# A change to a kernel

A Trainium2 kernel in Tile. Each change is traced through the code before it is run; then its result is given, and at the end why.

## The inputs

From the reference program:

~~~python
D_MODEL = 1024
BATCH = 1
SEQ = 2048
DEPTH = 1
DEC_BATCH = 1
DEC_SEQ = 64
PAST_LEN = 512
CHUNK = 64
D_MIX = D_MODEL
SSM_WIDTH = D_MIX // 2
SSM_GROUP = 16
SSM_GROUPS = SSM_WIDTH // SSM_GROUP
SSM_STATE = 64
SSM_BLOCK = 128
ATTN_WIDTH = D_MIX - SSM_WIDTH
HEAD_DIM = 64
N_HEADS = ATTN_WIDTH // HEAD_DIM
Q_BLOCK = 128
ATTN_SCALE = HEAD_DIM ** -0.5
NORM_EPS = 1e-6
IN_WIDTH = 2 * SSM_WIDTH + 4 * ATTN_WIDTH + N_HEADS
IN_SPLITS = [SSM_WIDTH, 2 * SSM_WIDTH, 2 * SSM_WIDTH + ATTN_WIDTH, 2 * SSM_WIDTH + 2 * ATTN_WIDTH,
             2 * SSM_WIDTH + 3 * ATTN_WIDTH, 2 * SSM_WIDTH + 4 * ATTN_WIDTH]
kernel_name = 'hymba_s5_fox_stream_step'
~~~

The reference program's inputs, by name, type and shape:

~~~text
x_prompt: float32 [1, 2048, 1024]
x_sample: float32 [1, 64, 1024]
cache_k: float32 [1, 1, 512, 8, 64]
cache_v: float32 [1, 1, 512, 8, 64]
cache_logf: float32 [1, 1, 512, 8]
state_ssm_re: float32 [1, 1, 32, 64]
state_ssm_im: float32 [1, 1, 32, 64]
c_prompt: float32 [1, 1024]
c_sample: float32 [1, 1024]
w_ada: float32 [1, 1024, 3072]
b_ada: float32 [1, 3072]
norm_g: float32 [1, 1024]
w_in: float32 [1, 1024, 3080]
b_f: float32 [1, 8]
q_norm_g: float32 [1, 64]
k_norm_g: float32 [1, 64]
ssm_log_dt: float32 [1, 32]
ssm_a_re: float32 [1, 32, 64]
ssm_a_im: float32 [1, 32, 64]
ssm_b_re: float32 [1, 32, 64, 16]
ssm_b_im: float32 [1, 32, 64, 16]
ssm_c_re: float32 [1, 32, 16, 64]
ssm_c_im: float32 [1, 32, 16, 64]
ssm_d: float32 [1, 32, 16]
w_glu: float32 [1, 512, 512]
b_glu: float32 [1, 512]
w_out: float32 [1, 1024, 1024]
~~~

## The kernel

This version passes the check below. Parts that the changes do not touch are left out, as marked.

~~~python
import math
from contextlib import ExitStack, contextmanager
from types import SimpleNamespace
import concourse.bass as bass
import concourse.tile as tile
from concourse import mybir
F32 = mybir.dt.float32
F32R = mybir.dt.float32r
BF16 = mybir.dt.bfloat16
AF = mybir.ActivationFunctionType
ALU = mybir.AluOpType
AX = mybir.AxisListType
PSUM = bass.MemoryType.PSUM
DRAM = bass.MemoryType.DRAM
P = 128
D = 1024
KT = D // P
SEQ = 2048
# ... lines 19 to 21 left out
G = 32
NS = 64
PG = 16
SW = 512
# ... lines 26 to 31 left out
TC = 8
NCH = SEQ // TC
NCS = DEC // TC
CW = NCH + NCS
# ... lines 36 to 46 left out
R_S5K = (150.5, 170.75)
R_S5W = (170.75, 182)
R_S5U = (182, 200)
R_GLU = (110.25, 172.25)
R_AUP = (172.25, 200)
R_ALO = (0, 110.25)
# ... lines 53 to 58 stand in the diff
        self.segs, self.used = [], []
        self.add(segs)
        self.bufs = bufs
        self.rings = {}
    def again(self, key, shape, dtype):
        size, i, slots, made = self.rings[key]
        at, n = slots[(i - 1) % len(slots)], math.prod(shape[1:]) * 4
        if (at, n, dtype) not in made:
            made[at, n, dtype] = self.nc.alloc_sbuf_tensor_at(
                "%s_%d_%d" % (key, at, len(made)), [P, math.prod(shape[1:])], dtype, offset=SBUF + at).ap()
        return shaped(made[at, n, dtype], shape, dtype)
    def add(self, segs):
        self.segs += [[int(1024 * a), int(1024 * b)] for a, b in segs]
    def join(self):
        old, self.segs = sorted(x for x in self.segs if x[1] > x[0]), []
        for a, b in old:
            if self.segs and self.segs[-1][1] == a:
                self.segs[-1][1] = b
            else:
                self.segs.append([a, b])
    def fill(self, first, last):
        self.segs = []
        at = int(1024 * first)
        for a, b in sorted(self.used) + [(int(1024 * last), 0)]:
            if a > at:
                self.segs.append([at, a])
            at = b
    def take(self, n):
        for s in self.segs:
            if s[1] - s[0] >= n:
                s[0] += n
                self.used.append((s[0] - n, s[0]))
                return s[0] - n
        raise ValueError("region too small for %d bytes: %s" % (n, self.segs))
    def room(self, n):
        return sum((s[1] - s[0]) // n for s in self.segs)
    def ring(self, tag, size, bufs):
        self.rings.setdefault(tag, [size, 0, [], {}])[2].extend(self.take(size) for _ in range(bufs))
    def tile(self, shape, dtype, name=None, tag=None, bufs=None):
        n = math.prod(shape[1:]) * (2 if dtype == BF16 else 4)
        key = tag or name
        if key not in self.rings:
            self.ring(key, -(-n // 32) * 32, bufs or self.bufs)
        size, i, slots, made = self.rings[key]
        self.rings[key][1] += 1
        assert n <= size
        at = slots[i % len(slots)]
        if (at, n, dtype) not in made:
            made[at, n, dtype] = self.nc.alloc_sbuf_tensor_at(
                "%s_%d_%d" % (key, at, len(made)), [P, math.prod(shape[1:])], dtype, offset=SBUF + at).ap()
        return shaped(made[at, n, dtype], shape, dtype)
    def at(self, key, at, shape, dtype):
        n = math.prod(shape[1:]) * 4
        made = self.rings.setdefault(("at", key), [0, 0, [], {}])[3]
        if (at, n, dtype) not in made:
            made[at, n, dtype] = self.nc.alloc_sbuf_tensor_at(
                "%s_%d_%d" % (key, at, len(made)), [P, math.prod(shape[1:])], dtype, offset=SBUF + at).ap()
        return shaped(made[at, n, dtype], shape, dtype)
# ... lines 117 to 130 left out
class Banks:
    def __init__(self, mem, *banks):
        self.banks = [mem[b] for b in banks]
    def tile(self, shape, dtype, name=None, tag=None):
        t = self.hold()
        self.free(t)
        return shaped(t[:, :math.prod(shape[1:])], shape, dtype)
    def hold(self):
        return self.banks.pop(0)
    def free(self, t):
        self.banks.append(t)
def shaped(t, shape, dtype):
    if t.dtype != dtype:
        t = t.bitcast(dtype)
    t = t[:shape[0]]
    if len(shape) > 2:
        names = ["d%d" % i for i in range(len(shape) - 1)]
        t = t.rearrange("p (%s) -> p %s" % (" ".join(names), " ".join(names)),
                        **{m: v for m, v in zip(names, shape[1:])})
    return t
def Step(tc, a, o, ctx):
    nc = tc.nc
    nosync = mybir.DependencyInfo(mybir.DependencyClass.NoSync, mybir.DependencyReason.DATA)
    S, PL = nc.scalar, nc.gpsimd
    V, PE = Chain(tc, nc.vector, nosync), Chain(tc, nc.tensor, nosync)
    def pool(name, bufs=1, space=None, es=ctx, **kw):
        if space is not None:
            kw["space"] = space
        return es.enter_context(tc.tile_pool(name=name, bufs=bufs, **kw))
    def bc(ap, shape):
        return ap.to_broadcast(shape)
    def padd(out, x, y, op=ALU.add):
        PL.tensor_tensor(out, x, y, op=op)
    def pmul(out, x, y):
        padd(out, x, y, ALU.mult)
# ... lines 166 to 180 left out
    dram = pool("dram", 1, DRAM)
    u_d = dram.tile([TC, SW, CW], F32, name="u_d")
    q_d = dram.tile([NT, SW], F32, name="q_d")
    z_d = dram.tile([D, TC, CW], F32, name="z_d")
    ys_d = dram.tile([TC, SW, CW], F32, name="ys_d")
    ma_d = dram.tile([SW, TC, CW], F32, name="ma_d")
    ms_d = dram.tile([SW, TC, CW], F32, name="ms_d")
    gt_d = dram.tile([2, D], F32, name="gt_d")
# ... lines 189 to 195 stand in the diff
    cst = Region(nc, R_CST)
    def banks(es, name, n, w=512):
        return [pool("%s%d" % (name, i), 1, PSUM, es).tile([P, w], F32, name="%s%d" % (name, i)) for i in range(n)]
    psum = banks(ctx, "bank", 2)
    ident = cst.tile([P, P], F32, name="ident")
    PL.memset(ident, 0.0)
    PL.affine_select(out=ident, in_=ident, compare_op=ALU.not_equal, fill=1.0, base=0,
                     pattern=[[-1, P]], channel_multiplier=1)
    identr = cst.tile([P, P], F32R, name="identr")
    V.tensor_copy(identr, ident)
# ... lines 206 to 211 left out
    sel = [cst.tile([P, P], BF16, name="sel%d" % i) for i in range(4)]
# ... lines 213 to 219 left out
    kg = cst.tile([P, HD], F32, name="kg")
    qg = cst.tile([P, HD], F32, name="qg")
    bfb = cst.tile([P, H], F32, name="bfb")
    def params():
        nc.sync.dma_start(bfb, a["b_f"][0].partition_broadcast(P))
        nc.sync.dma_start(kg, a["k_norm_g"][0].partition_broadcast(P))
# ... lines 226 to 232 stand in the diff
            for h in range(2):
                PL.affine_select(out=x[:, h], in_=x[:, h], compare_op=ALU.not_equal, fill=1.0,
                                 base=-64 * h - (0 if low else -64), pattern=[[-1, P]], channel_multiplier=1)
                if row is not None:
                    y = x[:, h, :64] if low else x[:, h, 64:]
                    PL.affine_select(out=y, in_=y, compare_op=ALU.not_equal, fill=0.0, base=-64 * h - row,
                                     pattern=[[0, 64]], channel_multiplier=1)
                    y = x[:, h, 64:] if low else x[:, h, :64]
                    PL.affine_select(out=y, in_=y, compare_op=ALU.not_equal, fill=1.0, base=-64 * h - row,
                                     pattern=[[0, 64]], channel_multiplier=1)
                V.tensor_copy(sel[i][64 * h:64 * h + 64], x[64 * h:64 * h + 64, h])
        for i, sign in enumerate((1, 1, -1, -1)):
            x = tmp.tile([P, 2, 64], F32, name="tri")
            V.memset(x, 0.0)
            for h in range(2):
                PL.affine_select(out=x[:, h], in_=x[:, h], compare_op=ALU.is_ge, fill=NEG, base=64 * h * sign,
                                 pattern=[[sign, 64]], channel_multiplier=-sign)
                if i in (0, 3):
                    PL.affine_select(out=x[:, h], in_=x[:, h], compare_op=ALU.not_equal, fill=NEG,
                                     base=-64 * h - (0 if i == 0 else 63), pattern=[[0, 64]], channel_multiplier=1)
                V.tensor_copy(tri[64 * h:64 * h + 64, i], x[64 * h:64 * h + 64, h])
# ... lines 254 to 257 left out
    mcol = cst.tile([P, 52], F32, name="mcol")
    gsc = cst.tile([P, KT, 2], F32, name="gsc")
    shf = cst.tile([P, KT, 2], F32, name="shf")
# ... lines 261 to 264 left out
    def split(x, hi, lo, eh=None, el=None, keep=False):
        eh = eh or S
        if eh is V:
            V.tensor_copy(hi, x)
        else:
            i = S.copy(hi, x)
            if keep:
                tc.keep_in_program_order(i)
        if el is V:
            V.tensor_tensor(lo, x, hi, op=ALU.subtract)
        else:
            padd(lo, x, hi, ALU.subtract)
    def rsq(out, ss, n):
        V.tensor_scalar(out, ss, 1.0 / n, EPS, op0=ALU.mult, op1=ALU.add)
        PL.tensor_tensor(out, out, bc(mhalf[:out.shape[0]], list(out.shape)), op=ALU.pow)
    def table(name, *funcs):
        seen = [i for i in nc.cur_bb.bb.instructions if isinstance(i, mybir.InstActivation) and i.func in funcs]
        load = S.preload_act_table_set(name)
        for i in seen:
            tc.add_manual_dep(load.ins, i.name, nosync)
        tables.append(load.ins)
# ... lines 286 to 299 left out
    def mm3(ps, ah, al, bh, bl, first, last):
        PE.matmul(ps, ah, bh, start=first, stop=False)
        PE.matmul(ps, ah, bl, start=False, stop=False)
        PE.matmul(ps, al, bh, start=False, stop=last)
    return SimpleNamespace(**locals())
class Ada:
    def __init__(self, e):
# ... lines 307 to 314 stand in the diff
        nc.sync.dma_start(rows[8:16], a["c_sample"].rearrange("o (k p) -> (o k) p", p=P))
        nc.sync.dma_start(rows[16:24], a["norm_g"].rearrange("o (k p) -> (o k) p", p=P))
        nc.sync.dma_start(rows[24:48], a["b_ada"].rearrange("o (k p) -> (o k) p", p=P))
        nc.sync.dma_start(rows[48:52], a["b_glu"].rearrange("o (k p) -> (o k) p", p=P))
        self.brow = sb.tile([2, D], F32, name="brow")
        nc.sync.dma_start(self.brow, a["b_ada"][0, 2 * D:3 * D].partition_broadcast(2))
        pt = self.ps.tile([P, 512], F32, name="pt")
        PE.transpose(pt[:, :P], rows, e.ident)
        V.tensor_copy(e.mcol, pt[:, :52])
        V.tensor_scalar(e.hbg, e.mcol[:, 48:52], 0.5, None, op0=ALU.mult)
        th = sb.tile([P, 16], F32, name="th")
        S.activation(th, e.mcol[:, 0:16], AF.Tanh, scale=0.5)
        sg = sb.tile([P, 16], F32, name="sg")
        V.tensor_scalar(sg, th, 0.5, 0.5, op0=ALU.mult, op1=ALU.add)
        self.cT = sb.tile([P, KT, 32], F32, name="cT")
# ... lines 330 to 372 stand in the diff
            V.tensor_tensor(gt, pt[:2], self.brow[:, cs], op=ALU.add)
# ... lines 374 to 384 stand in the diff
        self.ht = Region(e.nc)
        self.hs = ([0, 512], [36, 512]), ([16, 640], [52, 576])
        self.dec = Region(e.nc, (70, 72), bufs=1)
        self.wp = Region(e.nc, R_WP)
# ... lines 389 to 398 stand in the diff
        if g == 3:
            t.append((16, DEC, 1))
        return t
    def parts(self, g):
        return tuple(self.ht.at("h%d" % i, 1024 * at, [P, KT, w], F32R) for i, (at, w) in enumerate(self.hs[g % 2]))
    def load(self, g, i0):
        e = self.e
        xs = self.normed[g, i0] = []
        for i, r, s in self.tiles(g)[i0:i0 + 2]:
            x = self.xp.tile([P, D], F32, tag="x", name="x", bufs=4)
            e.nc.sync.dma_start(x[:r], e.rows(e.x_s if s else e.x_p, i))
            xs.append((x, r))
    def scale(self, g, i0, keep=False):
        e = self.e
        for x, r in self.normed[g, i0]:
# ... lines 414 to 416 left out
            if keep:
                e.tc.keep_in_program_order(q)
            e.rsq(ss[:r], ss[:r], D)
            e.V.tensor_scalar(x[:r], x[:r], ss[:r], None, op0=ALU.mult)
    def norm(self, g, steps=False):
        e = self.e
        nc, V, S, PL, PE = e.nc, e.V, e.S, e.PL, e.PE
        self.h[g] = hi, lo = self.parts(g)
        ts = self.tiles(g)
        for i0 in range(0, len(ts), 2):
            s = ts[i0][2]
            if not steps:
                if (g, i0) not in self.normed:
                    self.load(g, i0)
                self.scale(g, i0)
            xs = self.normed.pop((g, i0))
            c0 = P * i0
            w = sum(r for _, r in xs)
            for k in range(0, KT, 2):
                pt = self.pst.tile([P, 2, 256], F32, tag="tr", name="tr")
                for k2 in range(2):
                    c = 0
# ... lines 439 to 444 stand in the diff
                                 bias=e.shf[:, k + k2, s:s + 1])
                e.split(hf[:, :, :w], hi[:, k:k + 2, c0:c0 + w], lo[:, k:k + 2, c0:c0 + w], eh=V, el=V)
# ... lines 447 to 463 stand in the diff
            for c, n in cs:
                self.e.nc.sync.dma_start(st[:, :, off:off + n],
                                         self.e.w_in[P * k0:P * k0 + 512, c:c + n].rearrange("(k p) c -> p k c", p=P))
                off += n
            w.st.append(st)
        return w
    def part(self, w):
        k = len(w.hi)
        st = w.st[k // 4]
        h, l = (self.wp.tile([P, 2, 264], F32R, tag="w" + x, name="w" + x, bufs=5) for x in ("hi", "lo"))
        self.e.split(st[:, k % 4:k % 4 + 2, :w.n], h[:, :, :w.n], l[:, :, :w.n], el=self.e.V)
        w.hi += [h[:, 0], h[:, 1]]
        w.lo += [l[:, 0], l[:, 1]]
    PARTS = [("k", 1536, 0), ("k", 1792, 256), ("v", 2048, 0), ("v", 2304, 256), ("q", 1024, 0), ("q", 1280, 256),
             ("z", 512, 0), ("z", 768, 256), ("z", 2560, 512), ("z", 2816, 768)]
    def columns(self, kind, base):
        return [(base, 256)] + ([(3072, 8)] if (kind, base) == ("k", 1536) else [])
    def blocks(self, kind, row, gs, w):
        for g in gs:
            if kind in "uz":
                for c in range(2):
                    pieces = [(0, 512)] if kind == "z" else [(0, 256), (256, 256)]
                    for t0, n in [(0, 256), (256, 320)] if g == 3 else pieces:
                        yield n // 256, g, self.channels(kind, row + P * c, slice(c * P, c * P + P), g, t0, n, w)
            else:
                for i, tile in enumerate(self.tiles(g)):
                    yield 1, g, self.natural(kind, row, g, i, tile, w)
    def channels(self, kind, row, cs, g, t0, n, w):
        e = self.e
        hi, lo = self.h[g]
        t, m = 2 * g + t0 // NCH, n // NCH
        pm = self.ps.tile([P, 512], F32, tag="mm", name="mm")
        for k in range(KT):
            e.mm3(pm[:, :n], w.hi[k][:, cs], w.lo[k][:, cs], hi[:, k, t0:t0 + n], lo[:, k, t0:t0 + n], k == 0, k == KT - 1)
            if k % 2:
                yield
        if kind == "u" and n == 256:
            x = self.ev.tile([P, 256], F32, tag="ev", name="ue", bufs=4)
# ... lines 502 to 508 stand in the diff
                         pm[:, 256:n].rearrange("p (t c) -> p t c", t=TC))
                e.nc.sync.dma_start(e.u_d[:, row:row + P, NCH:].rearrange("t p c -> p t c"),
                                    x[:, 256:n].rearrange("p (t c) -> p t c", t=TC))
            return
        e.act(x[:, :n], pm[:, :n], AF.Tanh, scale=0.5)
        yield
        e.V.scalar_tensor_tensor(x[:, :n], x[:, :n], 1.0, pm[:, :n], op0=ALU.add, op1=ALU.mult)
        e.nc.sync.dma_start(e.z_d[row:row + P, t:t + m, :NCH], x[:, :m * NCH].rearrange("p (t c) -> p t c", t=m))
        if n == 320:
            e.nc.sync.dma_start(e.z_d[row:row + P, :, NCH:], x[:, 256:n].rearrange("p (t c) -> p t c", t=TC))
    def natural(self, kind, c0, g, i, tile, w):
        e = self.e
        V, S, PE = e.V, e.S, e.PE
        hi, lo = self.h[g]
        nr, r, s = tile
        n = w.n
        pm = self.ps.tile([P, 512], F32, tag="mm", name="mm")
        t = self.ev.tile([P, 256], F32, tag="ev", name="ev", bufs=4)
        cs = slice(i * P, i * P + r)
        for k in range(KT):
            if s == 0:
                e.mm3(pm[:r, :n], hi[:, k, cs], lo[:, k, cs], w.hi[k][:, :n], w.lo[k][:, :n], k == 0, k == KT - 1)
            else:
                for j, x in enumerate((w.hi[k], w.lo[k])):
                    PE.matmul(pm[:, :n], hi[:, k, 512:640], x[:, :n], start=k == j == 0, stop=k == KT - 1 and j == 1)
            if k % 2:
                yield
        if s:
            both = self.dec.tile([P, 264], F32, name="both")
            S.copy(both[:r, :n], pm[r:, :n])
            V.tensor_tensor(both[:r, :n], both[:r, :n], pm[:r, :n], op=ALU.add)
            pm = both
        S.copy(t[:r], pm[:r, :256])
        if n > 256:
            f = e.lf[:r, 16 if s else 8 * (nr % 2) + nr // 2]
            S.copy(f, pm[:r, 256:264])
            e.padd(f, f, e.bfb[:r])
        yield
        if kind != "v":
            tv = t[:r].rearrange("p (h d) -> p h d", d=HD)
            ss = self.ev.tile([P, 4], F32, tag="qss", name="qss", bufs=4)
            sq = self.dec.tile([P, HD], BF16, name="hsq")
            for h in range(4):
                S.activation(sq[:r], tv[:, h], AF.Square, accum_out=ss[:r, h:h + 1])
            e.rsq(ss[:r], ss[:r], HD)
            yield
            gw = e.qg if kind == "q" else e.kg
            V.tensor_tensor(tv, tv, e.bc(ss[:r].unsqueeze(2), [r, 4, HD]), op=ALU.mult)
# ... lines 557 to 568 stand in the diff
            bs = list(self.blocks(kind, row, gs, w))
# ... lines 570 to 576 stand in the diff
                turns = [[0, 0], [0, 1], [1, 1], [0, 1]] if first else [list(range(len(now)))] * (KT // 2)
                for k, turn in enumerate(turns):
                    for i in turn:
                        next(now[i][2])
                    share += each
                    if k < KT // 2 - 1:
                        share = self.aside(side, share)
                if at == 0 and more:
                    nw = self.fetch(*self.columns(*stretches[j + 1][:2]))
                at += len(now)
                with self.e.tc.high_priority():
                    for _, _, b in now:
                        next(b, None)
                    if nw and not nw.hi and max(2, len(bs) - 5) <= at <= len(bs) - 2:
                        self.part(nw)
                    if nw and at == len(bs):
                        while len(nw.hi) < KT:
                            self.part(nw)
                    for _, _, b in now if kind in "kq" else ():
                        next(b, None)
                if after and (at == len(bs) or bs[at][1] != g):
                    after(g)
                share = self.aside(side, share)
                with self.e.tc.high_priority():
                    for _, _, b in now:
                        for _ in b:
                            pass
            w = nw
    @staticmethod
    def aside(side, share):
        while share >= 1:
            share -= 1
            next(side, None)
        return share
    def began(self, g):
        self.forget = g
        if not g:
            self.ev.rings["th"][2].pop()
    def logs(self):
        e = self.e
        nc, V, S, sb, lf = e.nc, e.V, e.S, self.ev, e.lf
        e.table("natural_log_exp_and_others", AF.Tanh, AF.Gelu_apprx_tanh)
        ab = sb.tile([P, 17, H], F32, tag="lab", name="lab", bufs=1)
        e.act(ab, lf, AF.Abs)
        e.act(ab, ab, AF.Exp, scale=-1.0)
        e.act(ab, ab, AF.Ln, bias=1.0)
        e.table("gelu_apprx_tanh_and_others", AF.Exp, AF.Ln, AF.Abs)
        V.scalar_tensor_tensor(lf, lf, 0.0, ab, op0=ALU.min, op1=ALU.subtract)
        lf_p, lf_s = e.o["lf_p"][0, 0], e.o["lf_s"][0, 0]
        nc.sync.dma_start(lf_p.rearrange("(f p t) h -> p f (t h)", f=2, t=TC), lf[:, :16].rearrange("p (f t) h -> p f (t h)", f=2))
        nc.sync.dma_start(e.rows(lf_s, 16), lf[:DEC, 16])
        nc.sync.dma_start(lf[:, :16], lf_p.rearrange("(t p) h -> p t h", p=P))
        cl = self.cl = sb.tile([P, 5, H], F32, tag="cl", name="cl", bufs=1)
# ... lines 630 to 632 left out
    def logf(self, ps):
        e = self.e
        V, PE, sb = e.V, e.PE, self.ev
# ... lines 636 to 641 left out
            pt = ps.tile([P, 512], F32, name="pt")
# ... lines 643 to 652 left out
class S5:
# ... lines 654 to 659 left out
        self.ps = self.pst = Banks(e.psum, 5, 6, 7, 0, 4)
        self.us = {}
    def setup(self):
        e = self.e
        nc, V, S, PL, PE, a = e.nc, e.V, e.S, e.PL, e.PE, e.a
        cp = self.cp
        sb = Region(e.nc, (R_S5K[0], R_S5U[1]))
        def tl(name, shape, p=sb):
# ... lines 668 to 696 left out
        pt = self.pst.tile([P, 512], F32, tag="tr", name="tr")
# ... lines 698 to 706 left out
        def ts(out, x, s1, s2=None, op0=ALU.mult, op1=ALU.add):
# ... lines 708 to 716 left out
        e.act(self.r8, lam, AF.Exp, scale=float(TC))
# ... lines 718 to 721 left out
        ts(kk, kk, 12582912.0, op0=ALU.add)
# ... lines 723 to 747 left out
        hs = tl("hs", [G])
        e.act(hs, ang, AF.Sin, scale=0.5)
        e.table("gelu_apprx_tanh_and_others", AF.Sin)
        yield
        cs = tl("cs", [G])
# ... lines 753 to 856 left out
    def consts(self, s):
        e = self.e
        nc, V, S, PL, PE = e.nc, e.V, e.S, e.PL, e.PE
# ... lines 860 to 866 left out
        tc, ts = (p.tile(sh, F32, tag="tmp", name="tmp", bufs=1) for p in (wk, self.up))
# ... lines 868 to 873 left out
        V.tensor_tensor(tc, ai, bi, op=ALU.mult)
        V.tensor_tensor(cv, ar, br, op=ALU.mult)
# ... lines 876 to 885 left out
        V.tensor_tensor(cv, cv, tc, op=ALU.subtract)
        btt = wk.tile([P, GS, TC, PG], F32, tag="btt", name="btt", bufs=1)
        add = lin(btt, self.b1, self.pre[:, gs, 0:TC], self.b2, self.pim[:, gs, 0:TC], [P, GS, TC, PG], ALU.add)
# ... lines 889 to 898 left out
        pt = self.pst.tile([P, 512], F32, tag="tr", name="tr")
# ... lines 900 to 904 left out
        pt = self.pst.tile([P, 512], F32, tag="tr", name="tr")
# ... lines 906 to 927 left out
    def load(self, s):
        us = self.us[s] = self.up.tile([P, GS, CW], F32, name="us", bufs=3)
        for g in range(GS):
            self.e.nc.sync.dma_start(us[:, g], self.group(self.e.u_d, GS * s + g))
    def run(self, s):
        e = self.e
        nc, V, S, PL, PE = e.nc, e.V, e.S, e.PL, e.PE
# ... lines 935 to 942 left out
        ps = []
# ... lines 944 to 984 left out
        V.tensor_tensor(aa, aa, bb, op=ALU.add)
# ... lines 986 to 988 left out
        nc, V, S, PL, PE = e.nc, e.V, e.S, e.PL, e.PE
# ... lines 990 to 1002 left out
        for _ in range(5):
# ... lines 1004 to 1029 left out
        nc, V, S, PL, PE = e.nc, e.V, e.S, e.PL, e.PE
# ... lines 1031 to 1035 left out
        pt = self.pst.tile([P, 512], F32, tag="tr", name="tr")
# ... lines 1037 to 1043 left out
class Attn:
# ... lines 1045 to 1065 left out
        self.kv, self.values, self.q, self.ready = {}, {}, {}, {}
# ... lines 1067 to 1076 left out
    def bias(self, ps):
        e = self.e
        nc, V, S, PE = e.nc, e.V, e.S, e.PE
        tmp = Region(e.nc, R_GLU)
# ... lines 1081 to 1086 left out
        pt = ps.tile([P, 512], F32, tag="tr", name="tr")
# ... lines 1088 to 1095 left out
        for h in range(2):
            V.tensor_copy(cx[:, :, 64 * h], e.bc(one[:, 0:1], [P, 21]))
            c = e.cm.rearrange("p (a b) t -> p t a b", b=2)[:, :, :, h]
            hi, lo = (cx[:, :, 64 * h + 1:64 * h + 9].rearrange("p t (a b) -> p t a b", b=2)[:, :, :, i] for i in range(2))
# ... lines 1100 to 1109 left out
        for hp, ms in enumerate(self.mq):
# ... lines 1111 to 1122 left out
    def claim(self, shape, tag, last, dtype=F32R):
# ... lines 1124 to 1135 left out
    def load(self):
        e = self.e
        nc = e.nc
        if not self.todo or len(self.loaded) == 4:
            return
        what, hp, kind = self.todo[0]
        if what == "k":
            new = kind == "n"
            if not self.can("kw" if new else "ks", 2):
                return
            nt, rows = (1, DEC) if new else (4, P)
            w = nt * rows
            t0 = 20 if new else 16 if kind == "c" else 4 * kind
            last = self.last(hp, kind)
            c = slice(hp * P, hp * P + P)
            kn = self.mem.tile([P, 4, P], F32, tag="kn", name="kn")
            if new:
                nc.sync.dma_start(kn[:rows, 0], e.k_s[:, c])
            else:
                kd, r0 = (e.ck, 0) if kind == "c" else (e.k_p, 512 * kind)
                nc.sync.dma_start(kn, kd[r0:r0 + 512, c].rearrange("(t p) c -> p t c", p=P))
            hi, lo = (self.claim([P, w], "kw" if new else "ks", last) for _ in range(2))
            self.kv[hp, kind] = hi, lo, self.kb[:, t0 * P:], nt, rows, kind
        else:
            if not self.can("qs", 2):
                return
            i = hp
            hp, qt = self.order[i]
            nt, rows = (4, P) if qt < 4 else (1, P)
            c = slice(hp * P, hp * P + P)
            kn = self.mem.tile([P, 4, P], F32, tag="kn", name="kn")
            if qt < 4:
                nc.sync.dma_start(kn, e.q_d[512 * qt:512 * qt + 512, c].rearrange("(t p) c -> p t c", p=P))
            else:
                nc.sync.dma_start(kn[:64, 0], e.q_d[SEQ:NT, c])
                nc.sync.dma_start(kn[64:128, 0], e.q_d[SEQ:NT, c])
            hi, lo = (self.claim([P, 512], "qs", i) for _ in range(2))
            self.q[i] = hi, lo
        self.loaded.append((self.unit, self.todo.pop(0), kn, nt, rows, hi, lo))
# ... lines 1175 to 1180 left out
        for kind in self.kinds(qt):
# ... lines 1182 to 1200 left out
        ps = self.twin()
# ... lines 1202 to 1213 left out
    def turned(self, late, to=None):
        e = self.e
        if self.smq and (late or self.smq[0][0] < self.unit) and self.can("sm", 1):
            _, i, nt = self.smq.pop(0)
# ... lines 1218 to 1226 left out
        _, (what, i, _), x, nt, rows, hi, lo = self.loaded.pop(0)
        pt = self.f.tile([P, 512], F32, tag="tr", name="tr") if to is None else to
# ... lines 1229 to 1237 left out
    def biases(self):
        e = self.e
        while len(self.bias_at) < len(self.jobs):
# ... lines 1241 to 1248 left out
            t0 = 20 if new else 16 if kind == "c" else 4 * kind
# ... lines 1250 to 1258 left out
    def maxima(self):
        e = self.e
        V = e.V
# ... lines 1262 to 1274 left out
        if t == pi == 0:
            self.pm = self.mem.tile([P, 4, 2, 4], F32, tag="pm", name="pm")
        qh = self.q[i][0]
        kh, kl, kb, kt, rows, kind = self.kv[hp, kinds[pi]]
        cb = self.bias_at[self.job]
        ts = slice(t * P, t * P + P)
        n = (t + 1) * P if kind == qt else (kt - 1) * P + rows
        ps = self.twin()
# ... lines 1283 to 1304 left out
        for j, (dst, lhs, rhs) in enumerate(ops):
# ... lines 1306 to 1338 left out
    def scores(self, tile, kd, t):
        e = self.e
        V, PL = e.V, e.PL
        kh, kl, kb, kt, rows, kind = self.kv[tile.hp, kd]
# ... lines 1343 to 1348 left out
        ps = self.twin()
        ops = []
        for a, b in ((kh, qh), (kl, qh), (kh, ql), (kb, sm)):
            for h in range(2):
                hs = slice(64 * h, 64 * h + 64)
# ... lines 1354 to 1377 left out
    def decoded(self, tile):
# ... lines 1379 to 1381 left out
        for kd in ("c", "n"):
            kh, kl, kb, kt, rows, kind = self.kv[tile.hp, kd]
            ps = self.twin()
            for t in range(kt):
                kc = slice(t * P, t * P + rows)
                ops = []
                for a, b in ((kh, qh), (kl, qh), (kh, ql), (kb, sm)):
                    for h in range(2):
                        hs = slice(64 * h, 64 * h + 64)
# ... lines 1391 to 1424 left out
        pt = self.f.tile([P, 512], F32, tag="tr", name="sum") if tile.qt < 4 else e.psum[0][:, P:2 * P]
# ... lines 1426 to 1449 left out
    def run(self, out):
# ... lines 1451 to 1457 left out
        self.st = 1
        e.V.strict = True
# ... lines 1460 to 1468 left out
        for at, unit in enumerate(units):
# ... lines 1470 to 1500 left out
            i, blocks, first, last = unit[0]
# ... lines 1502 to 1571 left out
        for _ in range(16):
# ... lines 1573 to 1579 left out
        e.V.strict = False
        return weights
class Glu:
# ... lines 1583 to 1585 left out
        self.steps = 2 * TC
        self.y, self.yt, self.z = {}, {}, {}
    def start(self):
# ... lines 1589 to 1591 left out
        st = []
        for k in range(0, 4, 2):
            st.append(self.wk.tile([P, 2, SW], F32, tag="wgs", name="wgs"))
# ... lines 1595 to 1597 left out
        for _ in range(3):
# ... lines 1599 to 1608 left out
    def load(self, b):
        if b < self.steps:
            t, j = divmod(b, 2)
            y = self.y[b] = self.wk.tile([P, 2, CW], F32, name="yt", bufs=6)
            self.e.nc.sync.dma_start(y, self.e.ys_d[t, 256 * j:256 * j + 256].rearrange("(k p) c -> p k c", p=P))
# ... lines 1614 to 1618 left out
    def part(self, b):
        if b < self.steps:
            hl = self.yt[b] = [self.wk.tile([P, 2, CW], F32R, name="y" + i, bufs=4) for i in "hl"]
            self.e.split(self.y[b], *hl)
    def mm(self, b):
# ... lines 1624 to 1630 left out
        for c in range(2):
            pg = self.ps.tile([P, CW], F32)
            cs = slice((2 * j + c) * P, (2 * j + c + 1) * P)
# ... lines 1634 to 1639 left out
        e.V.tensor_tensor(x, x, self.z[b], op=ALU.mult)
        e.nc.sync.dma_start(e.ms_d[256 * j:256 * j + 256, t].rearrange("(k p) c -> p k c", p=P), x)
class Out:
# ... lines 1643 to 1648 left out
        self.b, self.a, self.x, self.acc, self.tmp, self.gate = {}, {}, {}, {}, {}, {}
# ... lines 1650 to 1660 left out
    def operands(self, i):
# ... lines 1662 to 1666 left out
        e.tc.keep_in_program_order(e.V.tensor_tensor(b22, b22, b12, op=ALU.subtract))
        e.padd(b12, b12, b11, ALU.subtract)
        e.V.tensor_tensor(t2, b22, b11, op=ALU.add)
        e.padd(b21, b21, t2, ALU.subtract)
        for t, x in (("t3", b22), ("t1", b12), ("t2", t2), ("t4", b21)):
            hi = self.pre.tile([P, 256], F32R, name="ph", bufs=4)
# ... lines 1673 to 1675 left out
    def fetch(self, t, k, to=None):
        self.b[t, k] = to or tuple(self.mem.tile([P, 512], F32R, name="%s%s%d" % (x, t, k)) for x in "hl")
        for i in range(2):
            self.e.nc.sync.dma_start(self.b[t, k][i].bitcast(F32), self.e.t_d[t][k, i])
    def weights(self):
# ... lines 1681 to 1689 left out
        def part():
            st, key = late.pop(0)
            h, l = (mem.tile([P, 512], F32R, name="o%s%s%d" % ((x,) + key)) for x in "hl")
            e.tc.keep_in_program_order(e.S.copy(h, st))
            low = lambda: e.V.tensor_tensor(l, st, h, op=ALU.subtract)
            low() if self.idle() else self.lows.append(low)
            self.b[key] = h, l
        for k in range(4):
            for i, j in blocks:
# ... lines 1699 to 1709 left out
                st = mem.tile([P, 512], F32, name="ost")
# ... lines 1711 to 1769 left out
    def load(self, p, *js):
        for j in js or (0, 1):
            m = self.mem.tile([P, 4, 2 * P], F32, tag="m%d" % j, name="m%d" % j)
            self.e.nc.sync.dma_start(m, (self.e.ms_d, self.e.ma_d)[j][:, p, :NCH].rearrange("(k p) c -> p k c", p=P))
            self.a.update({(p, "a%d%d" % (i + 1, j + 1)): m[:, :, P * i:P * i + P] for i in range(2)})
# ... lines 1775 to 1786 left out
    def split(self, p, *names, keep=False):
        for name in names:
            hi, lo = (self.mem.tile([P, 4, P], F32R, tag="m" + x + name, name="m" + x) for x in "hl")
            self.e.split(self.a[p, name], hi, lo, el=self.e.V, keep=keep)
            self.a[p, name] = hi, lo
    def multiply(self, acc, a, b, first=True):
        ah, al = a
        for k in range(4):
            bh, bl = self.b[b, k]
            for q, (lhs, rhs) in enumerate(((ah, bh), (ah, bl), (al, bh))):
                self.e.PE.matmul(acc, lhs[:, k], rhs, start=first and k == q == 0, stop=k == 3 and q == 2,
                                 skip_group_check=True)
    def temp(self):
        return self.mem.tile([P, 512], F32, tag="ot", name="ot")
    def product(self, p, n):
        e = self.e
        S, V = e.S, e.V
        bank, a, b = self.PRODUCTS[n]
        first = n in (1, 5, 6)
# ... lines 1806 to 1854 left out
        for i, (lhs, rhs) in enumerate(ops):
# ... lines 1856 to 1869 left out
    def run(self, weights):
# ... lines 1871 to 1878 left out
        for _ in weights:
            pass
        self.load(2)
# ... lines 1882 to 1884 left out
        self.fetch("t3", 3, [self.mem.at("late", x, [P, 512], F32R) for x in self.mem.rings["ost"][2][:2]])
        for i, n in ((0, 1), (1, 1), (0, 0), (1, 0)):
            self.plain(i, n, 0)
        for k in range(4):
            self.fetch("t4", k, self.b["b12", k])
# ... lines 1890 to 1902 left out
        for p in range(1, 8):
# ... lines 1904 to 1922 left out
            if q:
                self.split(q, "s3", "a12")
                if q < 7:
                    self.load(q + 1)
            else:
                x = self.x[15][:, :512]
                e.V.tensor_tensor(self.tmp[p, 1], self.tmp[p, 1], self.gate[0, 0], op=ALU.mult)
                e.padd(x, x, self.tmp[p, 1])
            self.product(p, 3)
            self.product(p, 4)
def body(tc, a, o):
    with ExitStack() as top:
        e = Step(tc, a, o, top)
        low = top.enter_context(ExitStack())
        fixed = e.psum
        e.psum = e.banks(low, "low", 6) + fixed
        ip = InProj(e)
        s5 = S5(e)
# ... lines 1941 to 1977 stand in the diff
            ip.scale(3, 0, True)
            yield
            yield
            ip.scale(3, 2, True)
            yield
            for n, _ in enumerate(ip.norm(3, True)):
                if n == 3:
                    ip.load(3, 4)
                    for x in gates:
                        next(x)
                if n == 6:
                    ip.scale(3, 4, True)
# ... lines 1990 to 1993 left out
            for x in gates:
                for _ in x:
# ... lines 1996 to 1998 left out
            next(s5_setup)
            yield
        def rest():
            yield from second()
            ip.ev.rings["th"][2].append(int(1024 * R_TH))
            yield from s5_setup
            c = 0
            for n, _ in enumerate(s5.sets()):
                if n % 10 == 5 and ip.forget == 1:
                    ip.forget = n
                    ip.logs()
# ... lines 2010 to 2020 left out
            yield from ip.logf(s5.ps)
            made.append(Attn(e))
            yield
            yield from made[0].bias(s5.ps)
            made.append(Glu(e))
# ... lines 2026 to 2032 stand in the diff
                after = (lambda g: ip.get(g - 2)) if half[0] and i == 9 else None
                if not half[0] and not i:
                    after = ip.began
                ts.append((kind, base, row, half, {"v": 2, "z": 1.5}.get(kind, 1), after))
        ip.line(ts, side, w)
        n = 0
        for _ in side:
            n += 1
        if n:
            print("steps behind the projection:", n)
        at, glu = made
        low.close()
        e.psum = fixed
        with ExitStack() as es:
            at.twins = e.banks(es, "twin", 2, 1024)
            with ExitStack() as es2:
                glu.ps = Banks(e.banks(es2, "glu", 2), 0, 1)
                at.glu(glu)
            e.table("natural_log_exp_and_others", AF.Tanh, AF.Gelu_apprx_tanh)
            at.twins += e.banks(es, "twin", 1, 1024)
            weights = at.run(out)
        e.PE.strict = False
        out.ps = Banks(e.banks(top, "last", 6) + e.psum, *range(8))
# ... lines 2056 to 2063 left out
def kernel(**inputs):
# ... lines 2065 to 2069 left out
    for name in _INS:
        x = _np.ascontiguousarray(inputs[name])
        arrays[f"in_{name}_dram"] = x
        a[name] = nc.dram_tensor(f"in_{name}_dram", x.shape, mybir.dt.from_np(x.dtype), kind="ExternalInput").ap()
    for i, (name, shape) in enumerate(_OUTS):
        o[name] = nc.dram_tensor(f"out_{i}_dram", shape, F32, kind="ExternalOutput").ap()
# ... lines 2076 to 2079 left out
~~~

## The check

Each version is built for the chip and then run in the instruction-level simulator with its race detector on. The run must end, and the outputs must be finite and agree with the reference within bounds. A version can fail by a data race, a semaphore race, a deadlock, NaN or inf, wrong values, a read of memory that it has not written, or a refusal by the build. The simulator fills memory that was never written with NaN and refuses most reads of bytes that still belong to an earlier tile. Tile gives a tile its slot at its first write; tiles of one tag take their slots in the order in which the code first writes them, while other ready work may be reordered; a deadlock over slots is found when the kernel is built.

## Change 1, to the kernel above

~~~diff
--- before.py
+++ after.py
@@ -53,6 +53,8 @@
 R_PRE = (137, 150.5)
 R_CST = (200, 207.75)
 R_TH = 130.75
+R_HF = ((182.5, 194.5), (126.5, 130.5), (150.5, 166.5))
+R_MASK = (194.5, 196)
 class Region:
     def __init__(self, nc, *segs, bufs=1):
         self.nc = nc
@@ -189,7 +191,7 @@
     kd_d = dram.tile([NSET, 32 * GS * (2 * TC - 1), PG], F32, name="kd_d")
     cb_d = dram.tile([H, 21 * P], F32, name="cb_d")
     t_d = {t: dram.tile([4, 2, P, 512], F32, name=t) for t in ("t1", "t2", "t3", "t4")}
-    h_d = [[dram.tile([P, KT, 512], F32, name="h%d%d" % (g, i)) for i in range(2)] for g in range(2)]
+    h_d = [dram.tile([P, 2, KT, 256], F32, name="h%d" % g) for g in range(2)]
     def rows(ap, i):
         v = ap.rearrange("(c t) w -> t c w", t=TC)
         return v[i // 2, P * (i % 2):P * (i % 2) + P] if i < 16 else v
@@ -226,7 +228,7 @@
         nc.sync.dma_start(qg, a["q_norm_g"][0].partition_broadcast(P))
         V.tensor_scalar(qg, qg, HD ** -0.5, None, op0=ALU.mult)
     def masks():
-        tmp = Region(nc, R_S5W)
+        tmp = Region(nc, R_MASK)
         for i, (low, row) in enumerate(((True, 0), (False, None), (True, None), (False, 63))):
             x = tmp.tile([P, 2, P], F32, name="sel")
             V.memset(x, 0.0)
@@ -307,8 +309,9 @@
         nc, V, S, PL, PE, a = e.nc, e.V, e.S, e.PL, e.PE, e.a
         self.e = e
         self.sb = sb = Region(e.nc, R_S5C)
-        self.wp = Region(e.nc, (R_S5K[0], R_S5U[1] - 4), (18, 36), (54, 72), bufs=4)
-        self.ps = Banks(e.psum, 5, 6, 7)
+        self.scales = Region(e.nc, (18, 36), (54, 72), bufs=2)
+        self.wp = Region(e.nc, (R_S5K[0], R_S5U[1] - 4), bufs=2)
+        self.ps = Banks(e.psum, 6, 7)
         rows = sb.tile([P, P], F32, name="rows")
         V.memset(rows, 0.0)
         nc.sync.dma_start(rows[0:8], a["c_prompt"].rearrange("o (k p) -> (o k) p", p=P))
@@ -330,43 +333,32 @@
         V.memset(self.cT, 0.0)
         for s in range(2):
             V.tensor_tensor(self.cT[:, :, s], e.mcol[:, 8 * s:8 * s + 8], sg[:, 8 * s:8 * s + 8], op=ALU.mult)
-        self.mt = sb.tile([P, 24, 2], F32, name="mt")
+        self.sT = sb.tile([P, KT, 32], F32, name="sT")
+        V.memset(self.sT, 0.0)
         self.sel = sb.tile([P, 32], F32, name="sel")
         V.memset(self.sel, 0.0)
         for j in range(4):
             PL.affine_select(out=self.sel, in_=self.sel, compare_op=ALU.not_equal, fill=1.0, base=-32 * j,
                              pattern=[[-1, 32]], channel_multiplier=1)
-    def chunk(self, n):
-        for _ in self.steps(n):
-            pass
     def steps(self, n):
         e = self.e
         nc, V, S, PL, PE = e.nc, e.V, e.S, e.PL, e.PE
-        mt = self.mt
-        w = self.wp.tile([P, KT, 512], F32, name="wada")
+        w = (self.scales if n in (2, 3) else self.wp).tile([P, KT, 512], F32, name="wada")
         for k2 in range(2):
             x = nc.sync.dma_start(w[:, 4 * k2:4 * k2 + 4], e.w_ada[512 * k2:512 * k2 + 512, n * 512:n * 512 + 512]
                                   .rearrange("(k p) c -> p k c", p=P))
             if n > 3:
                 e.tc.keep_in_program_order(x)
         yield
-        pm = self.ps.tile([P, 512], F32, name="pm")
-        for r in range(2):
-            for j in range(4):
-                PE.matmul(pm[32 * j:32 * j + 32], self.cT[:, 4 * r + j], w[:, 4 * r + j],
-                          start=(r == 0), stop=(r == 1), skip_group_check=True)
-        ms = self.sb.tile([P, 512], F32, name="ms", bufs=2)
-        S.copy(ms, pm)
+        ms = self.fold(self.cT, lambda k: w[:, k])
         if n > 3:
             yield
+        pt = self.ps.tile([P, 512], F32, name="pt")
         if n < 4:
-            pt = self.ps.tile([P, 512], F32, name="pt")
             for i in range(4):
-                PE.transpose(pt[:, i * P:i * P + P], ms[:, i * P:i * P + P], e.ident)
-            V.tensor_reduce(mt[:, 4 * n:4 * n + 4], pt.rearrange("p (i j s) -> p i s j", i=4, s=32)[:, :, 0:2, :],
-                            axis=AX.X, op=ALU.add)
+                PE.matmul(pt[:, 2 * i:2 * i + 2], ms[:, i * P:i * P + P], self.sel[:, :2], start=True, stop=True)
+            mt = pt[:, :8].rearrange("p (i s) -> p i s", s=2)
         else:
-            pt = self.ps.tile([P, 512], F32, name="pt")
             PE.matmul(pt[:32], self.sel, ms, start=True, stop=True)
             gt = self.sb.tile([2, 512], F32, name="gt", bufs=2)
             cs = slice((n - 4) * 512, (n - 3) * 512)
@@ -374,11 +366,31 @@
             nc.sync.dma_start(e.gt_d[:, cs], gt)
         k = slice(4 * (n % 2), 4 * (n % 2) + 4)
         if n in (0, 1):
-            V.tensor_tensor(e.shf[:, k], mt[:, 4 * n:4 * n + 4], e.bc(e.mcol[:, 24:32][:, k].unsqueeze(2), [P, 4, 2]), op=ALU.add)
+            V.tensor_tensor(e.shf[:, k], mt, e.bc(e.mcol[:, 24:32][:, k].unsqueeze(2), [P, 4, 2]), op=ALU.add)
+            V.tensor_copy(self.sT[:, k, 0:1], e.shf[:, k, 0:1])
         if n in (2, 3):
-            V.tensor_tensor(e.gsc[:, k], mt[:, 4 * n:4 * n + 4], e.bc(e.mcol[:, 32:40][:, k].unsqueeze(2), [P, 4, 2]), op=ALU.add)
+            V.tensor_tensor(e.gsc[:, k], mt, e.bc(e.mcol[:, 32:40][:, k].unsqueeze(2), [P, 4, 2]), op=ALU.add)
             V.scalar_tensor_tensor(e.gsc[:, k], e.gsc[:, k], 1.0, e.bc(e.mcol[:, 16:24][:, k].unsqueeze(2), [P, 4, 2]),
                                    op0=ALU.add, op1=ALU.mult)
+    def fold(self, lhs, rhs):
+        e = self.e
+        n = rhs(0).shape[1]
+        pm = self.ps.tile([P, 512], F32, name="pm")
+        for r in range(2):
+            for j in range(4):
+                e.PE.matmul(pm[32 * j:32 * j + 32, :n], lhs[:, 4 * r + j], rhs(4 * r + j),
+                            start=(r == 0), stop=(r == 1), skip_group_check=True)
+        ms = self.sb.tile([P, 512], F32, name="ms", bufs=2)
+        e.S.copy(ms[:, :n], pm[:, :n])
+        return ms
+    def shifted(self, w):
+        e = self.e
+        ms = self.fold(self.sT, lambda k: w.st[k // 4][:, k % 4, :256])
+        pt = self.ps.tile([P, 512], F32, name="pt")
+        for c in range(2):
+            e.PE.matmul(pt[:, 2 * c:2 * c + 2], ms[:, c * P:c * P + P], self.sel[:, :2], start=True, stop=True)
+        w.bias = self.sb.tile([P, 4], F32, name="ub", bufs=2)
+        e.V.tensor_copy(w.bias, pt[:, :4])
 class InProj:
     def __init__(self, e):
         self.e = e
@@ -389,10 +401,11 @@
         self.xp = Region(e.nc, R_X, (R_S5U[1] - 4, R_S5U[1]))
         self.ev = Region(e.nc, R_EV, bufs=2)
         self.ev.ring("th", 2048, 2)
-        self.wlo = e.V
+        self.hf = Region(e.nc, *R_HF, bufs=16)
         self.ps = Banks(e.psum, 1, 2, 3)
         self.h = {}
         self.normed = {}
+        self.puts = []
         self.forget = -1
     def tiles(self, g):
         t = [(4 * g + i, P, 0) for i in range(4)]
@@ -439,6 +452,10 @@
                     for x, r in xs:
                         PE.transpose(pt[:, k2, c:c + r], x[:r, (k + k2) * P:(k + k2) * P + P], e.ident[:r, :r])
                         c += r
+                if g < 2:
+                    self.scaled(g, i0, k, pt)
+                    yield
+                    continue
                 hf = self.xp.tile([P, 2, 256], F32, tag="hf", name="hf", bufs=2)
                 for k2 in range(2):
                     S.activation(hf[:, k2, :w], pt[:, k2, :w], AF.Identity, scale=e.gsc[:, k + k2, s:s + 1],
@@ -447,17 +464,32 @@
                 if s:
                     V.tensor_copy(hi[:, k:k + 2, c0 + w:c0 + 2 * w], lo[:, k:k + 2, c0:c0 + w])
                 yield
-    def put(self, g):
-        for x, d in zip(self.h[g], self.e.h_d[g]):
-            for k in range(0, KT, 4):
-                yield self.e.nc.sync.dma_start(d[:, k:k + 4], x.bitcast(F32)[:, k:k + 4, :512])
+    def scaled(self, g, i0, k, pt):
+        e = self.e
+        ks, cs = slice(k, k + 2), slice(P * i0, P * i0 + 256)
+        hi, lo = (x[:, ks, cs] for x in self.h[g])
+        for k2 in range(2):
+            e.S.activation(hi[:, k2], pt[:, k2], AF.Identity, scale=e.gsc[:, k + k2, 0:1])
+            e.V.scalar_tensor_tensor(lo[:, k2], pt[:, k2], e.gsc[:, k + k2, 0:1], hi[:, k2], op0=ALU.mult,
+                                     op1=ALU.subtract)
+        hf = self.hf.tile([P, 2, 256], F32, name="hs")
+        e.padd(hf, hi, lo)
+        self.puts.append((e.h_d[g][:, i0 // 2, ks], hf))
+    def put(self, n):
+        for _ in range(n):
+            self.e.nc.sync.dma_start(*self.puts.pop(0))
     def get(self, g):
-        self.h[g] = self.parts(g)
+        e = self.e
+        hi, lo = self.h[g] = self.parts(g)
         for k in range(0, KT, 4):
-            for x, d in zip(self.h[g], self.e.h_d[g]):
-                self.e.nc.sync.dma_start(x.bitcast(F32)[:, k:k + 4, :512], d[:, k:k + 4])
+            for i in range(2):
+                e.nc.sync.dma_start(lo.bitcast(F32)[:, k:k + 4, 256 * i:256 * i + 256], e.h_d[g][:, i, k:k + 4])
+        for k in range(KT):
+            h, x, b = hi[:, k, :512], lo[:, k, :512], e.shf[:, k, 0:1]
+            e.S.activation(h, x.bitcast(F32), AF.Identity, bias=b)
+            e.V.scalar_tensor_tensor(x, x.bitcast(F32), b, h, op0=ALU.add, op1=ALU.subtract)
     def fetch(self, *cs):
-        w = SimpleNamespace(st=[], hi=[], lo=[], n=sum(n for _, n in cs))
+        w = SimpleNamespace(st=[], hi=[], lo=[], n=sum(n for _, n in cs), bias=None)
         for k0 in range(0, KT, 4):
             st = self.wp.tile([P, 4, 264], F32, tag="wst", name="wst", bufs=2)
             off = 0
@@ -502,7 +534,7 @@
         else:
             x = self.ev.tile([P, 512], F32, tag="th", name="th")
         if kind == "u":
-            e.S.copy(x[:, :256], pm[:, :256])
+            self.plus(x[:, :256], pm[:, :256], w.bias[:, cs.start // 64:cs.start // 64 + 1] if g < 2 else None)
             e.nc.sync.dma_start(e.u_d[TC - 1 - t, row:row + P, :NCH], x[:, :256])
             if n > 256:
                 e.S.copy(x[:, 256:n].rearrange("p (t c) -> p t c", t=TC)[:, ::-1],
@@ -557,12 +589,34 @@
             V.tensor_tensor(tv, tv, gw[:r].unsqueeze(1).to_broadcast([r, 4, HD]), op=ALU.mult)
         out = {"q": (e.q_d[:SEQ], e.q_d[SEQ:]), "k": (e.k_p, e.k_s), "v": (e.v_p, e.v_s)}[kind][s]
         e.nc.sync.dma_start(e.rows(out[:, c0:c0 + 256], nr), t[:r])
-    def line(self, stretches, side, ready=None):
-        w = ready
-        if not w:
-            w = self.fetch(*self.columns(*stretches[0][:2]))
-            for _ in range(4):
-                self.part(w)
+    def plus(self, out, x, bias):
+        if bias is None:
+            self.e.S.copy(out, x)
+        else:
+            self.e.S.activation(out, x, AF.Identity, bias=bias)
+    def first(self, w, banks, ad, cols):
+        e = self.e
+        nw = self.fetch(cols)
+        for n, (g, t0) in enumerate((g, t0) for g in range(2) for t0 in (0, 256)):
+            hi, lo = self.h[g]
+            ts = slice(t0, t0 + 256)
+            at = [0, 0]
+            for c in [0, 1] * 4 if n else [0, 0, 1, 1] * 2:
+                for k in range(at[c], at[c] + 2):
+                    cs = slice(P * c, P * c + P)
+                    e.mm3(e.psum[banks[2 * g + c]][:, ts], w.hi[k][:, cs], w.lo[k][:, cs], hi[:, k, ts], lo[:, k, ts],
+                          k == 0, k == KT - 1)
+                at[c] += 2
+            with e.tc.high_priority():
+                for c in range(2):
+                    x = self.ev.tile([P, 256], F32, tag="ev", name="ue", bufs=4)
+                    self.plus(x, e.psum[banks[2 * g + c]][:, ts], w.bias[:, 2 * c:2 * c + 1])
+                    e.nc.sync.dma_start(e.u_d[TC - 1 - 2 * g - t0 // 256, P * c:P * c + P, :NCH], x)
+                for _ in range((0, 0, 1, 3)[n]):
+                    self.part(nw)
+        ad.shifted(nw)
+        return nw
+    def line(self, stretches, side, w):
         share = 0
         for j, (kind, base, row, gs, rate, after) in enumerate(stretches):
             nw = None
@@ -570,7 +624,7 @@
             at = 0
             more = j + 1 < len(stretches)
             while at < len(bs):
-                first = j and not at and kind != "z"
+                first = not at and kind != "z"
                 now = bs[at:at + (2 if first or more and at == len(bs) - 2 else 1)]
                 g = now[-1][1]
                 each = sum(size for size, _, _ in now) * (rate[g] if isinstance(rate, dict) else rate) / (KT // 2)
@@ -1941,37 +1995,41 @@
         ip.pst = Banks(e.psum, 0, 4)
         ip.load(0, 0)
         ad = Ada(e)
+        e.masks()
+        chunks = {n: ad.steps(n) for n in (2, 3, 0, 1)}
+        next(chunks[2])
+        next(chunks[3])
         w = ip.fetch((0, 256))
+        ip.load(0, 2)
+        next(chunks[0])
+        for n in (2, 3):
+            next(chunks[n], None)
         for _ in range(4):
             ip.part(w)
-        for n in (0, 2, 1, 3):
-            ad.chunk(n)
         e.params()
-        for g in range(2):
-            for _ in ip.norm(g):
-                pass
-            if not g:
-                for _ in ip.put(g):
-                    pass
-        e.masks()
+        for n, _ in enumerate(ip.norm(0)):
+            if n == 3:
+                ip.load(1, 0)
+        ip.load(1, 2)
+        next(chunks[1])
+        next(chunks[0], None)
+        for _ in ip.norm(1):
+            pass
+        next(chunks[1], None)
+        ad.shifted(w)
         out = Out(e)
         s5_setup = s5.setup()
         made = []
         def second():
             ip.load(2, 0)
             ip.load(2, 2)
-            put = ip.put(1)
             yield
             for i0 in (0, 2):
                 ip.scale(2, i0, True)
-                e.tc.keep_in_program_order(next(put))
                 yield
             gates = [ad.steps(n) for n in (4, 5)]
-            e.tc.keep_in_program_order(next(put))
             yield
             for n, _ in enumerate(ip.norm(2, True)):
-                if n == 1:
-                    e.tc.keep_in_program_order(next(put))
                 if n % 4 == 3:
                     ip.load(3, n // 4 * 2)
                 yield
@@ -2026,7 +2084,9 @@
             yield from made[1].start()
         side = rest()
         e.PE.strict = True
-        ts = [("u", 0, 0, (0, 1), 0, None), ("u", 256, 256, (0, 1, 2), {0: 1, 1: 2, 2: 2}, None),
+        w = ip.first(w, (1, 2, 3, 5), ad, (256, 256))
+        ip.put(16)
+        ts = [("u", 256, 256, (0, 1, 2), {0: 1, 1: 2, 2: 2}, None),
               ("u", 0, 0, (2, 3), {2: 2.5, 3: 4}, None), ("u", 256, 256, (3,), 4, None)]
         for half in ((2, 3), (0, 1)):
             for i, (kind, base, row) in enumerate(ip.PARTS):
~~~

### Trace

1. Inventory, in diff order.
   - New `R_HF` and `R_MASK`. `h_d` becomes two DRAM tiles `[P, 2, KT, 256]`. `masks` moves to `R_MASK`.
   - `Ada`: separate `scales` region, `wp` with two slots, banks 6 and 7 only, `mt` dropped, `sT` added. Selection matmuls replace transposes and a reduction. `fold` and `shifted` are new.
   - `InProj`: ring `hf` of 16 slots, list `puts`, functions `scaled`, `put(n)`, new `get`, `w.bias`, `plus`, `first`. `line` takes a ready `w`.
   - `body`: chunk order 2, 3, 0, 1; early loads; put(16) after `first`; the first u stretch leaves `ts`.

2. Byte map of weights. `wada` is 8*512*4 = 16384 B. `scales` cuts 18-34 and 54-70 KiB. `wp` starts at 150.5, so its slots are 150.5-166.5 and 166.5-182.5. `hs` is 2*256*4 = 2048 B: six slots in 182.5-194.5, two in 126.5-130.5, eight in 150.5-166.5, exactly 16. The masks need 2*128*4 + 2*64*4 = 1536 B, exactly 194.5-196, and `xp` starts its second segment at 196. All these sums close.

3. Does an `hs` tile destroy a live chunk? norm(0) makes two i0 times four k = 8 tiles, slots 0-7, none in 150.5-166.5. norm(1) makes slots 8-15, on top of chunk 0's weights. `next(chunks[0], None)` precedes norm(1), so its matmuls have been recorded as readers. Chunk 1 sits in slot 1, untouched. Gate chunk 4 takes 150.5 again, but only inside `second`, after `ip.put(16)` has recorded the DMA reads of the `hs` tiles. Closed by order.

4. Does `h` collide with `scales`? parts(0) is 0-16 and 36-52; parts(1) is 16-36 and 52-70. Chunks 2 and 3 are consumed before norm(0), and norm(1) is the first to write their bytes after that. Closed.

5. Selection matmul. `sel[p, c]` is 1 where p = 32j + c. The product for block i is out[m, s] = sum over j of ms[32j+s, 128i+m], width 2, at columns 2i. `pt[:, :8]` viewed `(i s)` is therefore `[P, 4, 2]`, matching `e.shf[:, k]`. Each product starts and stops by itself, so clearing bits in the bank loses no sum. The tensor_tensor has one PSUM input, which VectorE allows.

6. Bias layout. `sT` is zeroed, then column 0 gets the prompt shift for k 0-3 and 4-7 from chunks 0 and 1. Both are finished before `ad.shifted(w)`. Output columns 0 and 2 hold the bias of c = 0 and c = 1. `first` reads `2 * c`; `channels` reads `cs.start // 64`, which is 0 or 2. Groups 2 and 3 pass None and carry the shift in `h` already. Closed.

7. Can `w.bias` be overwritten? `ub` has two slots and two calls. The gates reuse `ms` and `gt`, not `ub`. The first stretch gives four side steps over g=0 and eight over g=1. The setup generator starts after norm(2) and norm(3), so after the last biased block. The size of `R_S5C` is left out. `Ada.sb` grows by 1024 + 64 - 192 = 896 B; the total cannot be formed against an unseen limit.

8. x ring, four slots. load(0,0) and load(0,2) fill 0-3. load(1,0) comes at n == 3, after k = 6 has recorded the last transpose of slots 0 and 1. load(1,2) follows norm(0). Keys are found in `normed`. Closed.

9. `scaled`. ScalarE writes `hi` = x*gsc in F32R; VectorE writes `lo` from PSUM and `hi`; GpSimd adds two SBUF tensors into `hf`, with no PSUM operand. Both PSUM readers touch the same bank; Tile serializes same-bank pairs, and the Trainium skill's PSUM page needs exactly that guard by bank.

10. `get`. The put destination is `h_d[g][:, i0 // 2, ks]`, and the load puts index i at columns 256*i, so halves agree. `hi` has no DMA now; the activation writes all 8 k from `lo` plus bias. VectorE then overwrites `lo` in place with (x + b) - h. It needs `h`, so it comes after ScalarE's read. The Trainium skill's DMA page says two DMAs on one engine are unordered; put and get share the tracked `h_d` tile and are recorded in that order, so a completion wait stands between them.

11. `first`, n = 0. The order 0,0,1,1,0,0,1,1 visits each c four times, with k 0-7 once; the later order also gives four each. Banks are 1,2 for g=0 and 3,5 for g=1. Does the second half's start flag spoil the first half? The zero region is the whole bank, but the first half's group is complete and only bits are cleared, not data. The ScalarE read of columns 0-256 is recorded before the next matmuls into that bank, so the pair is ordered. `u_d` index 7 - 2g - t0//256 equals the one in `channels`.

12. Weight slots. `w` holds ring slots 0-3 of 5. `nw` takes slot 4 at n = 2, and 0, 1, 2 at n = 3 after all matmuls are recorded. Parts total 0+0+1+3 = 4, giving 8 k. `nw = self.fetch` overwrites `w.st` after `ad.shifted(w)`; `ad.shifted(nw)` precedes the next fetch in `line`. Closed.

13. `line`, j = 0, now pairs at once. Turns give block 0 2+1+0+1 = 4 nexts and block 1 0+1+2+1 = 4. Side steps: four during g=0 reach the gates yield; step five starts norm(2), which overwrites h[0] after its last reader. Eight steps finish norm(2) before g=2. `second` lost its puts but no yields.

14. Gates with two banks: `pm` is copied to `ms` before the yield, and `pt` is drained by VectorE into `gt`; no sum stays in a bank across a turn. `ms` has two slots for two gates. Closed.

15. Weighing. No ordering or value fault follows from the printed lines. The riskiest new access is the `hs` write over chunk 0's bytes at 150.5 KiB, closed by `next(chunks[0], None)` before norm(1). Remaining doubt is space in `R_S5C` and who owns 126.5-130.5, both set on lines left out. The forecast is a pass.

Verdict before the run: it passes the check (chance of passing: 77 in 100).

### Result

The version passed the check.

## Why change 1 passed

A near version read memory that it had not written, or went out of bounds:

~~~text
RuntimeError: Attempt to read data for sbuf tensor wada_154112_0_299 (id: 44) accessed memory that's potentially conflicting with
  - hs_154112_8_482 (line 109, 
~~~

From that version to this one:

~~~diff
--- before.py
+++ after.py
@@ -613,5 +613,5 @@
                     self.plus(x, e.psum[banks[2 * g + c]][:, ts], w.bias[:, 2 * c:2 * c + 1])
                     e.nc.sync.dma_start(e.u_d[TC - 1 - 2 * g - t0 // 256, P * c:P * c + P, :NCH], x)
-                for _ in range((0, 0, 2, 2)[n]):
+                for _ in range((0, 0, 1, 3)[n]):
                     self.part(nw)
         ad.shifted(nw)
@@ -2013,7 +2013,7 @@
         ip.load(1, 2)
         next(chunks[1])
-        for n, _ in enumerate(ip.norm(1)):
-            if n == 3:
-                next(chunks[0], None)
+        next(chunks[0], None)
+        for _ in ip.norm(1):
+            pass
         next(chunks[1], None)
         ad.shifted(w)
~~~

The risky spot is the shared bytes at 150.5 KiB. The third `R_HF` segment, `(150.5, 166.5)`, is the first `wp` slot, which `next(chunks[0])` fills with chunk 0's weights. norm(0) makes eight `hs` tiles, six in 182.5-194.5 and two in 126.5-130.5, so tile 8, norm(1)'s first, starts on those weights.

The line that keeps it right is `next(chunks[0], None)` before `for _ in ip.norm(1)`. It runs the rest of that generator, so `fold` records its matmul reads of `w` before any `hs` tile is written there. Chunk 1's slot, 166.5-182.5, is outside the ring, so its late finish is harmless.

The near version made that call at `n == 3` inside norm(1), after four `hs` writes. Its message names the pair: `wada_154112_0_299` read while `hs_154112_8_482` conflicts; 154112 is 150.5 * 1024. The deciding rule comes from the message and the stated check: for most reads, bytes that a later tile has taken cannot be read as the earlier one.

The other differing line guards a second spot. With five `whi`/`wlo` slots and `w` in 0-3, two parts at n = 2 would take slots 4 and 0, while the n = 3 matmuls still read slot 0. `(0, 0, 1, 3)` takes only slot 4 then. The message does not name this pair; alone it is not run.

On a chip. No chip run of this version is shown, and a pass in the simulator leaves that open.

The trace in hindsight. The forecast was right. Step 3 decided it: eight `hs` tiles from norm(0), slots 8-15 over chunk 0's weights, and `next(chunks[0], None)` before norm(1). Step 15 named this as the riskiest access, and the near version's message confirms that pair. Step 12 closed the other differing line: slot 4 at n = 2, then 0, 1, 2.



Step 7 left the size of `R_S5C` open, with 896 B of growth, and step 15 the owner of 126.5-130.5; both rest on left-out lines. The pass shows that neither fails the build or the check. Step 4's claim that norm(1) is the first to write the `scales` bytes also depends on `R_WP` and `R_X`, which are not printed.

To carry over. When a hand-placed ring reuses a weight buffer's bytes, count the tiles to find the first one that lands there, and check that the generator holding the last read of the weights is finished before that tile is written. Do the same for a prefetch inside a loop whose later trips still read the ring's oldest slot.
